# A change to a kernel

A Trainium2 kernel in Tile. Each change is traced through the code before it is run; then its result is given, and at the end why.

## The inputs

From the reference program:

~~~python
D_MODEL = 2048
BATCH = 1
SEQ = 256
DEPTH = 2
GRID_W = 64
N_BRANCH = 4
BRANCH_W = D_MODEL // N_BRANCH
SHORT_CONV = 3
HEAD_DIM = 64
N_Q_HEADS = BRANCH_W // HEAD_DIM
N_KV_HEADS = 2
KV_W = N_KV_HEADS * HEAD_DIM
Q_BLOCK = 128
ROPE_THETA = 10000.0
RWKV_N = 64
RWKV_H = BRANCH_W // RWKV_N
DECAY_LORA = 96
ICLR_LORA = 96
LONG_CONV = 31
RMS_EPS = 1e-6
GN_EPS = 64e-5
LN_EPS = 1e-5
SPLIT_SIZES = (
    BRANCH_W, BRANCH_W, BRANCH_W, BRANCH_W,
    BRANCH_W, KV_W, KV_W, BRANCH_W,
    BRANCH_W, BRANCH_W, BRANCH_W, BRANCH_W,
    BRANCH_W, BRANCH_W, BRANCH_W,
    N_BRANCH * D_MODEL,
)
P_IN = 13 * BRANCH_W + 2 * KV_W + N_BRANCH * D_MODEL
kernel_name = "bidir_parallel_hybrid_conv_gqa_rwkv7_conformer"
_first_inputs = setup_inputs
_narrow_inputs = setup_inputs
~~~

The reference program's inputs, by name, type and shape:

~~~text
x: float32 [1, 256, 2048]
norm_g: float32 [2, 2048]
w_in: float32 [2, 2048, 15104]
b_gate: float32 [2, 4, 2048]
conv_a_w: float32 [2, 3, 512]
q_norm_g: float32 [2, 64]
k_norm_g: float32 [2, 64]
w0: float32 [2, 2, 512]
w_lora_a: float32 [2, 2, 2048, 96]
w_lora_b: float32 [2, 2, 96, 512]
a0: float32 [2, 2, 512]
a_lora_a: float32 [2, 2, 2048, 96]
a_lora_b: float32 [2, 2, 96, 512]
mu_rkv: float32 [2, 2, 3, 512]
k_k: float32 [2, 512]
k_a: float32 [2, 512]
r_k: float32 [2, 8, 64]
gn_g: float32 [2, 512]
gn_b: float32 [2, 512]
dw_w: float32 [2, 31, 512]
dw_b: float32 [2, 512]
ln_g: float32 [2, 512]
ln_b: float32 [2, 512]
w_branch: float32 [2, 4, 512, 2048]
w_out: float32 [2, 2048, 2048]
final_norm_g: float32 [2048]
~~~

## The kernel

This version passes the check below. Parts that the changes do not touch are left out, as marked.

~~~python
import math
from contextlib import ExitStack, contextmanager
import numpy as np
import concourse.bass as bass
import concourse.tile as tile
from concourse import mybir
from concourse._compat import with_exitstack
F32 = mybir.dt.float32
F32R = mybir.dt.float32r
AF = mybir.ActivationFunctionType
ALU = mybir.AluOpType
AX = mybir.AxisListType
PSUM = bass.MemoryType.PSUM
DRAM = bass.MemoryType.DRAM
P = 128
D = 2048
S = 256
DEPTH = 2
W = 512
KT = D // P
NT = W // P
CH = 64
NCH = S // CH
LORA = 96
DECAY = math.exp(-0.5)
PAR = {}
# ... lines 27 to 32 left out
NPAR = _n
CST = {}
# ... lines 35 to 40 left out
NCST = _n
NKEEP = CST["bdones"]
C_A, C_B, C_C, C_D = 0, 2048, 2048 + 1280, 2048 + 1280 + 2048
C_G = 13 * W + 256
# ... lines 45 to 52 left out
    def hp(base, i):
        return [base + i * 64 + j for j in range(64)] + [base + (i + 4) * 64 + j for j in range(64)]
# ... lines 55 to 68 left out
TILES = tile_order()
SP, DVE, ACT = mybir.EngineType.SP, mybir.EngineType.DVE, mybir.EngineType.Activation
BR_ORDER = (0, 1, 3, 2)
def stream_order():
    t = lambda *names: [("B",) + x[:2] for n in names for x in TILES if x[0] in n]
    m = lambda br: [("M", br, g) for g in range(8)]
    return ([("L", j, 0) for j in range(3)] + t(("c_k", "c_r", "c_v"), ("k", "v"),
                                                ("q", "b_z", "a_cg", "a_x", "a_bg", "a_z"), ("d_gate", "d_val"))
            + [x for y in zip(m(0), m(1)) for x in y] + t(("d_z",)) + m(3) + t(("c_z",)) + m(2) + [("O", 0, g) for g in range(8)])
STREAM = stream_order()
NCHUNK = sum({"L": 2, "B": 2, "M": 5, "O": 4}[x[0]] for x in STREAM)
class Arena:
    U = 32
    def __init__(self, ap, words):
        self.ap, self.n = ap, words // self.U
        self.when = np.zeros(self.n)
        self.used = np.zeros(self.n, bool)
        self.live = {}
        self.peak = 0
    def get(self, words, keep=False, take=True, now=0.0):
        m = -(-words // self.U)
        best = None
        i = 0
        while i < self.n:
            if self.used[i]:
                i += 1
                continue
            e = i
            while e < self.n and not self.used[e]:
                e += 1
            if e - i >= m:
# ... lines 100 to 104 left out
        if best is None:
            if not take:
                return False
            raise MemoryError(f"arena: {words} words asked, {(~self.used).sum() * self.U} free, live "
                              + str(sorted(v[1] * self.U for v in self.live.values())))
        j = best[1]
        if not take:
            return True
        self.used[j:j + m] = True
        self.peak = max(self.peak, int(self.used.sum()) * self.U * 4)
        return j, m
    def free(self):
        return int((~self.used).sum()) * self.U
    def put(self, j, m, when):
        self.used[j:j + m] = False
        self.when[j:j + m] = when
class Side:
    def __init__(self, gen, at, lead):
        self.gen, self.at, self.lead, self.alive = gen, at, lead, True
        self.due = self.want = self.net = 0
        self.purse = self
class Engine:
    def __init__(self, k, name):
        self.k, self.name, self.real = k, name, getattr(k.tc.nc, name)
    def __getattr__(self, op):
        f = getattr(self.real, op)
        def call(out, *args, **kw):
# ... lines 132 to 147 left out
            else:
# ... lines 149 to 151 left out
                if self.name in k.clk:
                    start = max(k.clk[self.name], k.now)
                    k.clk[self.name] = start + cost
                    if k.rushing:
                        start = k.next[self.name] = max(k.next[self.name], k.now + k.BUSY)
                        k.next[self.name] += cost
# ... lines 158 to 163 left out
    def __init__(self, k):
        for n in ("tensor", "vector", "scalar", "gpsimd", "sync"):
            setattr(self, n, Engine(k, n))
class Kern:
    AHEAD = 3
    FAR = 1
    INFL = 1.05
    RAW = 9
    BUSY = 1.2
    SLACK = 0.4
    OVER = 1.5
    MM = -1.0
    RUN = 1056
    MC = -0.7
    PM = -1.5
    HP = -2.5
    LN = -3.6
    LEAD = 1.7
    TWAIT = 24.0
    XSTEP = 1.0
    PARTS = 1
    LATE = 3.0
    LEAD_A = 2.0
    LEAD_B = 1.8
    LEAD_D = 1.4
    TAP = 1.0
    DMA = 2.5
    SLABS = 9
    ARENA = (32 + 474 + 32 + 8 - 8 + 16 - 64 + 128 + 16 + 6 - 88 - 16 - 8 - 16 - 32 * FAR - 32 * PARTS - 16) * 32
    def __init__(self, ctx, tc, io):
        self.tc, self.io = tc, io
        self.now = self.due = self.landed = 0.0
        self.clk = {"vector": 0.0, "scalar": 0.0}
        self.ring = [0.0] * 4
        self.rushing = False
        self.next = dict(self.clk)
        self.nc = Clocked(self)
        pool = lambda name, space=None: ctx.enter_context(
            tc.tile_pool(name=name, bufs=1, space=space) if space else tc.tile_pool(name=name, bufs=1))
        self.cst = pool("cst")
        self.wp = pool("wp")
        self.sp = pool("sp")
        self.ps = pool("ps", PSUM)
        self.dr = pool("dr", DRAM)
        self.n = 0
        self.side = []
        self.cur = None
        self.arena = Arena(self.cst.tile([P, self.ARENA], F32, name="arena"), self.ARENA)
    def a(self, shape, keep=False):
        words = int(np.prod(shape[1:]))
        if self.cur is None:
            t = self.now
            while not self.arena.get(words, keep, False) and self.now < t + 50:
                self.now += 0.2
                self.pump()
        j, m = self.arena.get(words, keep, now=self.now)
        purse = self.cur.purse if self.cur else None
        if purse:
            purse.net += m * Arena.U
        ap = self.arena.ap[:, j * Arena.U:j * Arena.U + words]
        if len(shape) > 2:
            names = "abcd"[:len(shape) - 1]
            ap = ap.rearrange(f"p ({' '.join(names)}) -> p {' '.join(names)}",
                              **{k: v for k, v in zip(names, shape[1:])})
        self.arena.live[id(ap)] = (ap, m, purse, j)
        return ap
    def room(self, words):
        e = self.cur
        e.want, e.net = 0, 0
        while (self.arena.free() < words + 640 + sum(max(0, x.want - x.net) for x in self.side)
               or not self.arena.get(min(words, self.RUN), take=False)):
            yield 0.4
        e.want = words
    def f(self, *aps):
        for ap in aps:
            _, m, purse, j = self.arena.live.pop(id(ap))
            self.arena.put(j, m, max(self.now, self.due, self.landed + 3.0, *self.clk.values()) + self.OVER)
            if purse:
                purse.net -= m * Arena.U
    def slab(self, shape, dt=F32):
        self.n += 1
        return self.sp.tile(shape, dt, tag="slab", bufs=self.SLABS, name=f"slab_{self.n}")
    def scratch(self, shape):
        self.n += 1
        return self.dr.tile(shape, F32, name=f"scratch_{self.n}")
    def a1(self):
        return self.a([P, S])
    def psum(self, tag, bufs):
        self.n += 1
        return self.ps.tile([P, 512], F32, tag=tag, bufs=bufs, name=f"{tag}_{self.n}")
    def pside(self):
        self.ring = self.ring[1:] + [self.now + 1.5]
        return self.psum("sd", 4)
    def add(self, gen, lead=None):
        e = Side(gen, self.now, lead or self.LEAD)
        if self.cur:
            e.purse = self.cur.purse
        self.side.append(e)
        return e
    @contextmanager
    def rush(self):
        self.rushing = True
        with self.tc.high_priority():
            yield
        self.rushing = False
    def step(self, e):
        self.due = max(self.now, e.due)
        self.landed = 0.0
        self.cur = e
        c = next(e.gen, None)
        self.cur = None
        e.due = max(self.due, self.landed)
        if c is None:
            e.alive = False
            self.side.remove(e)
        else:
            e.at = self.now + c if c > 0 else e.due - c if c < 0 else e.due + self.SLACK
    def pump(self):
        for e in list(self.side):
            if e.at <= self.now and max(self.clk.values()) - self.now < e.lead and self.ring[-3] <= self.now:
                self.step(e)
    def drain(self, e):
        t = self.now
        e.lead = max(e.lead, self.LATE)
        while e.alive:
            if self.now > t + 300:
                raise RuntimeError(f"{e.gen.__name__} is stuck: {self.arena.free()} words free, "
                                   f"{[(x.gen.__name__, x.want, x.net, x.at) for x in self.side]}")
            self.now += 0.2
            self.pump()
    def consts(self):
        nc = self.nc
        self.c = self.cst.tile([P, NKEEP], F32, name="consts")
        k = lambda n, w: self.c[:, CST[n]:CST[n] + w]
        self.ident, self.ones = k("ident", P), k("ones", P)
        self.cos, self.sin = k("cos", S), k("sin", S)
        self.mlow, self.mup, self.scan, self.i64 = k("mlow", CH), k("mup", CH), k("scan", S), k("i64", CH)
        self.cen = k("cen", P)
        self.par = []
        for l in range(DEPTH):
            t = self.cst.tile([P, NPAR], F32, name=f"par{l}")
            self.par.append(t)
        e = self.cst.tile([P, 4], F32, name="eps")
        for i, v in enumerate((1e-6, 64e-5, 1e-5)):
            nc.gpsimd.memset(e[:, i:i + 1], v)
        self.e_rms, self.e_gn, self.e_ln = (e[:, i:i + 1] for i in range(3))
        def zeros(name, shape):
            t = self.cst.tile(shape, F32, name=name)
            nc.gpsimd.memset(t, 0.0)
            return t
        self.bd = {n: [zeros(f"bd{n}{i}", [P, *shape]) for i in range(m)] for n, m, shape in
                   (("T", 1, (NT * NCH, P)), ("X", 1, (NT * NCH, 32)), ("K", 1, (NCH, P)), ("E", 2, (4, 2, P)), ("M", 2, (2, P)), ("R", 2, (2, P)))}
        self.kz = zeros("kz", [P, 2, S])
        self.bdS = [zeros(f"bdS{i}", [P, P]) for i in range(4)]
        self.nS = 0
        self.rd = self.cst.tile([P, NT, NCH, CH], F32, name="rd")
    def pc(self, name, i=0):
        o = PAR[name] + i
        return self.par[self.l][:, o:o + 1]
    def stream(self):
        for l in range(DEPTH):
            for j in range(NCHUNK):
                yield self.io["w"][l, j]
    def wtile(self, tag, bufs, dt=F32):
        self.n += 1
        return self.wp.tile([P, 1024], dt, tag=tag, bufs=bufs, name=f"{tag}_{self.n}")
    def load(self):
        src = next(self.src, None)
        if src is None:
            return False
        raw = self.wtile("raw", 3 + self.FAR)
        with self.tc.high_priority():
            self.nc.sync.dma_start(raw, src)
        self.raws.append(raw)
        return True
    def fetch(self):
        nc = self.nc
        while len(self.raws) < 1 + self.FAR and self.load():
            pass
        if not self.raws:
            return False
        raw = self.raws.pop(0)
        hi = self.wtile("hi", 3, F32R)
        with self.tc.high_priority():
            nc.scalar.activation(hi, raw, AF.Copy)
        self.ready.append([hi, None, raw])
# ... lines 350 to 352 left out
    def low(self, w):
        if w[1] is None:
            w[1] = self.wtile("lo", 2, F32R)
            with self.tc.high_priority():
                self.nc.vector.tensor_tensor(w[1], w[2], w[0].bitcast(F32), ALU.subtract)
    def chunk(self):
        while len(self.ready) < self.AHEAD and self.fetch():
            pass
        w = self.ready.pop(0)
        self.low(w)
        if self.ready:
            self.low(self.ready[0])
        return w[:2]
    def passes(self, o, w, xs, first, last):
        nc = self.nc
        hi, lo = w
        for i, (c, x) in enumerate(xs):
            nc.tensor.matmul(o, hi[:, c * P:(c + 1) * P], x[:, 0, :], start=first and i == 0, stop=False)
            nc.tensor.matmul(o, hi[:, c * P:(c + 1) * P], x[:, 1, :], start=False, stop=False)
            self.pump()
        for i, (c, x) in enumerate(xs):
            nc.tensor.matmul(o, lo[:, c * P:(c + 1) * P], x[:, 0, :], start=False, stop=last and i == len(xs) - 1)
            self.pump()
    def wide(self, o, w, xs, first, last):
        nc = self.nc
        hi, lo = w
        for i, (c, x) in enumerate(xs):
            nc.tensor.matmul(o, hi[:, c * P:(c + 1) * P], x, start=first and i == 0, stop=False)
            self.pump()
        for i, (c, x) in enumerate(xs):
            nc.tensor.matmul(o[:, 0], lo[:, c * P:(c + 1) * P], x[:, 0, :], start=False, stop=last and i == len(xs) - 1)
            self.pump()
    def tile_b(self, src):
        self.tiles += 1
        o = self.psum(*(("mb", 1) if self.tiles == 4 else ("mg", 3))).rearrange("p (a t) -> p a t", a=2)
        for j in range(2):
            w = self.chunk()
            self.wide(o, w, [(k % 8, src[k // 4][:, k % 4]) for k in range(j * 8, j * 8 + 8)], j == 0, j == 1)
        return o
    def tile_branch(self, y):
        ps = self.psum("mb", 1)
        w = self.chunk()
        for j in range(2):
            self.passes(ps[:, j * S:(j + 1) * S], w, [(j * NT + k, y[:, k]) for k in range(NT)], True, True)
        return ps.rearrange("p (j t) -> p j t", j=2)
    def whole(self, out, ps):
        nc = self.nc
        with self.tc.high_priority():
            nc.scalar.activation(out, ps[:, 1], AF.Copy)
            nc.vector.tensor_tensor(out, ps[:, 0], out, ALU.add)
        return out
    def operand(self):
        return self.slab([P, 4, 2, S], F32R)
    def split(self, hi, lo, src, scale=1.0):
        nc = self.nc
        nc.scalar.activation(hi, src, AF.Copy, scale=scale)
        nc.vector.scalar_tensor_tensor(lo, src, scale, hi.bitcast(F32), ALU.mult, ALU.subtract)
    def new_rstd(self, sums):
        self.rbc = self.a([P, S], True)
        self.rsqrt(sums, 1.0 / D, self.e_rms, self.rbc)
    def first_x(self):
        nc = self.nc
        self.l = 0
        self.rstd = None
        self.xT = [self.operand() for _ in range(4)]
        self.xs = [self.a([P, 4, S], True) for _ in range(4)]
        with self.tc.high_priority(), self.tc.manual_schedule(engines={SP, ACT, DVE}):
            nc.scalar.preload_act_table_set("natural_log")
            self.load()
            nc.sync.dma_start(self.par[0], self.io["par"][0])
            for g in range(4):
                nc.sync.dma_start(self.xs[g], self.io["xT"][:, 4 * g:4 * g + 4, :])
                if g == 1:
                    self.load()
            self.load()
            nc.sync.dma_start(self.c, self.io["cst"][:, :NKEEP])
            self.load()
            nc.sync.dma_start(self.par[1], self.io["par"][1])
            self.fetch()
            sq = None
            for g, xt in enumerate(self.xs):
                for j in range(4):
                    self.split(self.xT[g][:, j, 0, :], self.xT[g][:, j, 1, :], xt[:, j], self.pc("norm_g", 4 * g + j))
                if g == 1:
                    self.fetch()
            for g, xt in enumerate(self.xs):
                s = self.a([P, 4, S])
                nc.scalar.activation(s, xt, AF.Square)
                if g == 0:
                    sq = s
                    self.fetch()
                else:
                    nc.vector.tensor_tensor(sq, sq, s, ALU.add)
                    self.f(s)
            nc.vector.tensor_tensor(sq[:, 0:2], sq[:, 0:2], sq[:, 2:4], ALU.add)
            nc.vector.tensor_tensor(sq[:, 0], sq[:, 0], sq[:, 1], ALU.add)
            sums = self.pside()[:, :S]
            nc.tensor.matmul(sums, self.ones, sq[:, 0], start=True, stop=True)
            self.new_rstd(sums)
            self.f(sq)
    def late_rstd(self, sq):
        yield 5.0
        sums = self.pside()[:, :S]
        self.nc.tensor.matmul(sums, self.ones, sq[:, 0], start=True, stop=True)
        self.new_rstd(sums)
        self.f(sq)
    def normalise(self, h):
        nc = self.nc
        while self.rstd and self.rstd.alive:
            yield 0.3
        for x in self.xs:
# ... lines 464 to 476 left out
    def evac(self, out, ps):
        self.whole(out, ps)
        if self.raw and self.rstd:
            self.drain(self.rstd)
        if self.raw:
            self.nc.vector.tensor_tensor(out, out, self.rbc, ALU.mult)
    def silu2(self, z):
        nc = self.nc
        s, y = self.a([P, S], True), self.a1()
        self.whole(y, z)
        nc.scalar.activation(s, y, AF.Tanh, scale=0.5)
        nc.vector.scalar_tensor_tensor(s, s, 1.0, y, ALU.add, ALU.mult)
        self.f(y)
        return s
    def finish(self, ys, i, y):
        self.split(ys[:, i, 0, :], ys[:, i, 1, :], y)
    def rsqrt(self, ps, scale, eps, out, made=None):
        nc = self.nc
        def after(i, prev, kind):
            self.tc.add_manual_dep(i.ins, prev.ins.name, mybir.DependencyInfo(kind, mybir.DependencyReason.DATA),
                                   reason="tables")
            return i
        sync, order = mybir.DependencyClass.Sync, mybir.DependencyClass.NoSync
        with self.tc.high_priority():
            if made:
                i = after(nc.scalar.preload_act_table_set("natural_log"), made, sync)
            ln = nc.scalar.activation(out, ps, AF.Ln, scale=scale, bias=eps)
            if made:
                after(ln, i, order)
            i = after(nc.scalar.preload_act_table_set("exp_and_others"), ln, order)
            after(nc.scalar.activation(out, out, AF.Exp, scale=-0.5), i, order)
    def branch_a(self, ys, i, u, bg, z):
        nc = self.nc
        yield from self.room(256)
        y = self.a1()
        w = [self.pc("conv_a", j * NT + i) for j in range(3)]
        nc.vector.tensor_scalar(y, u[:, 0:S], w[0], None, ALU.mult)
        nc.vector.scalar_tensor_tensor(y, u[:, 1:S + 1], w[1], y, ALU.mult, ALU.add)
        nc.vector.scalar_tensor_tensor(y, u[:, 2:S + 2], w[2], y, ALU.mult, ALU.add)
        self.f(u)
        yield 0.9
        nc.vector.tensor_tensor(y, y, bg, ALU.mult)
        nc.vector.tensor_tensor(y, y, z, ALU.mult)
        self.finish(ys, i, y)
        self.f(bg, z, y)
        yield 1.1
    def parts(self, x):
        self.n += 1
        n = int(np.prod(x.shape[1:]))
        t = self.wp.tile([P, 2, 512], F32R, tag="part", bufs=self.PARTS, name=f"part_{self.n}")
        hi, lo = t[:, 0, :n], t[:, 1, :n]
        view = lambda a: a.rearrange("p (a t) -> p a t", a=x.shape[1]) if len(x.shape) > 2 else a
        self.nc.scalar.activation(view(hi), x, AF.Copy)
        self.nc.vector.tensor_tensor(view(lo), x, view(hi).bitcast(F32), ALU.subtract)
        return hi, lo
    def exact(self, ps, stationary, parts):
        hi, lo = parts
        self.nc.tensor.matmul(ps, stationary, hi, start=True, stop=False)
        return self.nc.tensor.matmul(ps, stationary, lo, start=False, stop=True)
    def head_rstd(self, x):
        nc = self.nc
        out = self.a1()
        nc.scalar.activation(out, x, AF.Square)
        parts = self.parts(out)
        yield self.HP
        ps = self.pside()[:, :S]
        self.rsqrt(ps, 1.0 / 64, self.e_rms, out, self.exact(ps, self.bdr, parts))
        yield 0
        return out
    def norm_rope(self, x, rs, g, dst):
        nc = self.nc
        xn = self.a1()
        nc.vector.scalar_tensor_tensor(xn, x, g, rs, ALU.mult, ALU.mult)
        t = self.a1()
        nc.vector.tensor_tensor(t, xn, self.cos, ALU.mult)
        parts = self.parts(xn)
        yield self.HP
        ps = self.pside()
        self.exact(ps[:, :S], self.permr, parts)
        nc.vector.tensor_tensor(xn, ps[:, :S], self.sin, ALU.mult)
        for sl, d in dst:
            nc.vector.tensor_tensor(d, t[sl], xn[sl], ALU.add)
        self.f(t, xn)
        yield self.MM
    def branch_b(self, k, v, qz):
        nc = self.nc
        lo, hi = slice(0, 64), slice(64, 128)
        rs = yield from self.head_rstd(k)
        kz = self.kz
        yield from self.norm_rope(k, rs, self.pc("kg"), [(lo, kz[lo, 0, :]), (hi, kz[hi, 1, :])])
        vt = self.a1()
        ps = self.pside()
# ... lines 569 to 573 left out
        for i in range(NT):
            while len(qz) <= i:
                yield 0.5
            q, bz = qz[i]
            if i == 0:
                ys = self.ys[1] = self.operand()
            yield from self.room(2400)
            rs = yield from self.head_rstd(q)
            qr = self.a1()
            yield from self.norm_rope(q, rs, self.pc("qg"), [(slice(0, P), qr)])
            self.f(q, rs)
            pt = self.a([P, 2, 2, S])
# ... lines 586 to 622 left out
            nc.vector.tensor_tensor(bz, ps[:, :S], bz, ALU.mult)
            self.finish(ys, i, bz)
            self.f(bz)
            yield 0.5
        self.f(vt)
    def conv_d(self, acc, i, u):
        nc = self.nc
        w = lambda j: self.pc("dw_w", j * NT + i)
        a = acc[:, i]
        nc.vector.tensor_scalar(a, u[:, 0:S], w(0), self.dwb2[:, i:i + 1], ALU.mult, ALU.add)
        for j in range(1, 31):
            nc.vector.scalar_tensor_tensor(a, u[:, j:j + S], w(j), a, ALU.mult, ALU.add)
            yield self.TAP
        self.f(u)
    def branch_d(self, acc, convs, dz):
        nc = self.nc
        for i in range(NT):
            while len(convs) <= i:
                yield 0.5
            yield from convs[i]
        while self.merged < 1:
            yield 0.5
        ys = self.ys[3] = self.operand()
        yield 0
        sq = self.a([P, 2, S])
        nc.vector.tensor_tensor(sq[:, 0:2], acc[:, 0:2], acc[:, 2:4], ALU.add)
        nc.vector.tensor_tensor(sq[:, 0], sq[:, 0], sq[:, 1], ALU.add)
        yield self.LN
        ps = self.pside()
        nc.tensor.matmul(ps[:, :S], self.ones, sq[:, 0], start=True, stop=True)
        for i in range(NT):
            nc.vector.scalar_tensor_tensor(acc[:, i], ps[:, :S], -1.0 / W, acc[:, i], ALU.mult, ALU.add)
            nc.scalar.activation(sq[:, int(i > 0)], acc[:, i], AF.Square)
            if i:
                nc.vector.tensor_tensor(sq[:, 0], sq[:, 0], sq[:, 1], ALU.add)
        yield self.LN
        ps = self.pside()
        made = nc.tensor.matmul(ps[:, :S], self.ones, sq[:, 0], start=True, stop=True)
        self.f(sq)
        rs = self.a1()
        self.rsqrt(ps[:, :S], 0.25 / W, self.e_ln, rs, made)
        yield 0
        for i in range(NT):
            while len(dz) <= i:
                yield 0.5
            x = self.a1()
            nc.vector.scalar_tensor_tensor(x, acc[:, i], 0.5, rs, ALU.mult, ALU.mult)
            nc.scalar.activation(x, x, AF.Identity, scale=self.pc("ln_g", i), bias=self.pc("ln_b", i))
            t = self.a1()
            nc.scalar.activation(t, x, AF.Tanh, scale=0.5)
            yield 0
            nc.vector.scalar_tensor_tensor(x, t, 1.0, x, ALU.add, ALU.mult)
            self.f(t)
            nc.vector.scalar_tensor_tensor(x, x, 0.5, dz[i], ALU.mult, ALU.mult)
            self.finish(ys, i, x)
            self.f(x, dz[i])
            yield 1.0
        self.f(rs, acc)
    def rwkv(self, rkv, tl, cz):
        nc = self.nc
        lo, hi = slice(0, 64), slice(64, 128)
        v4 = lambda x: x.rearrange("p (c t) -> p c t", c=NCH)
        ysum = self.a([P, NT, S], True)
        l = self.l
        for d in range(2):
            kb = self.slab([P, NT, NCH, 2, CH])
            rd = self.rd
            dend = self.a([P, NT, NCH], True)
            gs = self.slab([P, NT, NCH, P])
            av2 = self.slab([P, 2, NT, S])
            al, vv = av2[:, 0], av2[:, 1]
            scr = self.scratch([P, NT * NCH, CH])
            flip = lambda x: x[:, ::-1] if d else x
            for p0 in range(0, NT, 2):
                pp = slice(p0, p0 + 2)
                v5 = lambda x: x.rearrange("p a (c t) -> p a c t", c=NCH)
                while self.cv < p0 + 1:
                    yield 0.5
                yield from self.room(3136)
                lbs = []
                for i in range(2):
                    lb = self.a([P, 2, P])
                    nc.gpsimd.dma_start(lb[:LORA], self.io["lorab"][l, d, :, :, (p0 + i) * P:(p0 + i + 1) * P])
                    lbs.append(lb)
                yield 0.3
                r2, k2 = self.a([P, 2, S]), self.a([P, 2, S])
                v2 = vv[:, pp]
                for i in range(2):
                    df = self.a([P, 3, S])
                    for j in range(3):
                        u = rkv[j][:, p0 + i]
                        prv = u[:, S + 1:1:-1] if d else u[:, 0:S]
                        nc.scalar.activation(df[:, j], prv, AF.Copy, scale=self.pc("mu", (d * 3 + j) * NT + p0 + i))
                    yield 0
                    for j, m in enumerate((r2, k2, v2)):
                        u = rkv[j][:, p0 + i]
                        cur = u[:, S:0:-1] if d else u[:, 1:S + 1]
                        o = (d * 3 + j) * NT + p0 + i
                        nc.vector.scalar_tensor_tensor(m[:, i], cur, self.omu[:, o:o + 1], df[:, j], ALU.mult, ALU.add)
                    self.f(df)
                    yield 0.4
                sg, ai = self.a([P, 2, S]), self.a([P, 2, S])
                rs = self.a([P, 2, S])
                for i in range(2):
                    nc.scalar.activation(rs[:, i], k2[:, i], AF.Square, scale=self.pc("k_k", p0 + i))
                yield 0
                for i in range(2):
                    p, lb = p0 + i, lbs[i]
                    ps = self.pside()
                    for j in range(2):
                        nc.tensor.matmul(ps[:, j * S:(j + 1) * S], lb[:LORA, j], tl[j][d][:LORA], start=True, stop=True)
                    self.f(lb)
                    nc.scalar.activation(flip(sg[:, i]), ps[:, :S], AF.Tanh, scale=0.5, bias=self.w0h[:, d * NT + p:d * NT + p + 1])
                    nc.scalar.activation(flip(ai[:, i]), ps[:, S:], AF.Tanh, scale=0.5, bias=self.a0h[:, d * NT + p:d * NT + p + 1])
                    yield 0.8
                parts = self.parts(rs)
                yield self.PM
                ps = self.pside()
                self.exact(ps, self.bdr, parts)
                made = nc.vector.tensor_scalar(rs, ps.rearrange("p (a t) -> p a t", a=2), 1e-24, None, ALU.max)
                self.rsqrt(rs, 1.0, 0.0, rs, made)
                yield 0.8
                nc.vector.tensor_scalar(sg, sg, 0.5, 0.5, ALU.mult, ALU.add)
                for i in range(2):
                    nc.vector.tensor_tensor_scan(sg[:, i], self.scan, sg[:, i], 0.0, ALU.mult, ALU.add)
                pi = self.a([P, 2, NCH, CH + 1])
                nc.vector.memset(pi[:, :, :, 0:1], 1.0)
                nc.scalar.activation(pi[:, :, :, 1:], v5(sg), AF.Exp, scale=-DECAY)
                pv = sg
                nc.scalar.activation(pv, sg, AF.Exp, scale=DECAY)
                yield 1.0
                for i in range(2):
                    nc.vector.scalar_tensor_tensor(rs[:, i], k2[:, i], self.pc("k_k", p0 + i), rs[:, i], ALU.mult, ALU.mult)
                yield 0.6
                nc.vector.scalar_tensor_tensor(v5(al[:, pp]), v5(rs), -1.0, pi[:, :, :, :CH], ALU.mult, ALU.mult)
                nc.vector.scalar_tensor_tensor(rs, ai, 1.0, rs, ALU.add, ALU.mult)
                yield 1.0
                nc.vector.scalar_tensor_tensor(kb[:, pp, :, 1], v5(rs), 0.5, v5(pv), ALU.mult, ALU.mult)
# ... lines 761 to 763 left out
                yield 1.0
                nc.vector.scalar_tensor_tensor(ai, ai, 1.0, k2, ALU.add, ALU.mult)
                self.f(k2)
                nc.vector.tensor_tensor(kb[:, pp, :, 0], v5(ai), v5(pv), ALU.mult)
                self.f(pv)
                yield 1.0
                nc.vector.tensor_tensor(rd[:, pp], v5(r2), pi[:, :, :, 1:], ALU.mult)
                for i in range(2):
                    nc.vector.scalar_tensor_tensor(r2[:, i], r2[:, i], self.pc("r_k", p0 + i), ai[:, i], ALU.mult, ALU.mult)
                self.f(ai)
                yield 1.0
                nc.scalar.activation(dend[:, pp], pi[:, :, :, CH], AF.Copy)
                self.f(pi)
                yield 0
                parts = self.parts(r2)
                yield self.PM
                ps = self.pside()
                self.exact(ps, self.bdr, parts)
                ps2 = ps.rearrange("p (a t) -> p a t", a=2)
                if d == 0:
                    nc.vector.tensor_tensor(ysum[:, pp], ps2, v2, ALU.mult)
                else:
                    nc.vector.tensor_tensor(r2, ps2, v2, ALU.mult)
                    nc.vector.tensor_tensor(ysum[:, pp], ysum[:, pp], r2[:, :, ::-1], ALU.add)
                self.f(r2)
                for p in (p0, p0 + 1):
                    bd = self.bd["K"][0]
# ... lines 791 to 794 left out
                    ps4 = v4(ps)
                    for c in range(NCH):
                        nc.tensor.matmul(ps4[:, c], bd[:, c], kb[:, p, c],
                                         start=True, stop=True)
                    nc.vector.tensor_tensor(gs[:, p, :, 0:CH], ps4[:, :, 0:CH],
                                            self.mlow[:, None, :].to_broadcast([P, NCH, CH]), ALU.mult)
                    nc.scalar.activation(gs[:, p, :, CH:], ps4[:, :, CH:], AF.Copy)
                    nc.gpsimd.dma_start(scr[:, p * NCH:(p + 1) * NCH], gs[:, p, :, CH:])
                    yield 0.8
            self.f(tl[0][d], tl[1][d])
            if d == 1:
                self.f(*rkv)
            self.cur.want = 0
            yield 4.0
            yield from self.room(2304)
            mb = self.a([P, 32, 32])
            for h in range(2):
                for b in range(2):
                    q0, r0 = (h * 2 + b) * 16, h * 64 + b * 32
                    nc.gpsimd.dma_start(mb[q0:q0 + 16], scr[r0:r0 + 32, :, b * 32:b * 32 + 32].rearrange("r n c -> n r c"))
            xi = self.a([P, 32, 32])
            nc.gpsimd.memset(xi[:64], 0.0)
            nc.gpsimd.memset(xi[:64].rearrange("p a b -> p (a b)")[:, ::33], 1.0)
            yield 6.0
            for j in range(31):
                n, m = 31 - j, j + 1
# ... lines 821 to 832 left out
            self.f(xi, xt)
            self.cur.want = 0
            yield from self.room(1500)
            bd = self.bd
            ready = []
# ... lines 838 to 840 left out
            for p in range(NT):
# ... lines 842 to 844 left out
                s0 = None
                while len(ready) <= p:
                    yield 0.3
                bdt = bd["T"][0][:, p * NCH:(p + 1) * NCH]
                for half in range(2):
                    while pre.alive:
                        yield 0.3
                    ex, mk, w = out.pop()
# ... lines 853 to 857 left out
                    def mm2(lhs, rhs, c0=0):
                        ps = self.pside()
                        for c in range(c0, 2):
                            a, b = cols[c]
                            self.blocks(ps[:, a:b], lhs(c), rhs[:, a:b], True, True)
                        return ps
                    j3 = self.a([P, w])
                    with self.rush():
                        nc.scalar.activation(j3, mm2(lambda c: bdt[:, 2 * half + c], qq[:, 0])[:, :w], AF.Copy)
                    yield 0
                    hs = self.a([P, 2, P])
                    c0 = int(first)
                    ps = mm2(lambda c: ex[:, 3, c], j3, c0)[:, :2 * P].rearrange("p (c n) -> p c n", c=2)
                    with self.rush():
                        nc.vector.tensor_tensor(hs[:, c0:, 0:CH], ps[:, c0:, 0:CH], rd[:, p, 2 * half + c0:2 * half + 2], ALU.add)
                        nc.vector.tensor_tensor(hs[:, c0, CH:], ps[:, c0, CH:], self.i64, ALU.add)
                    ls = self.a([P, w])
                    with self.rush():
                        nc.vector.tensor_tensor(ls, mm2(lambda c: mk[:, c], j3)[:, :w], qq[:, 1, :w], ALU.add)
                    self.f(j3)
                    yield 0
                    for c in range(2):
                        a, b = cols[c]
                        ps = self.pside()
                        self.blocks(ps[:, :b - a], ex[:, 2, c], ls[:, a:b], True, s0 is None)
                        if s0 is not None:
                            self.blocks(ps[:, :b - a], s0, hs[:, c, :b - a], False, True)
                            self.f(s0)
                        t0 = P * half + CH * c
                        if b - a == P:
                            bs = self.bdS[self.nS % 4]
                            self.nS += 1
                            with self.rush():
                                nc.scalar.activation(bs[lo, 0:CH], ps[lo, CH:P], AF.Copy)
                                nc.scalar.activation(bs[hi, CH:P], ps[hi, CH:P], AF.Copy)
                        nc.scalar.activation(y[:, t0:t0 + CH], ps[:, 0:CH], AF.Copy)
                        yield 0
                        if b - a == P:
                            ps = self.pside()
                            nc.tensor.transpose(ps[:, :P], bs, self.ident)
                            s0 = self.a([P, P])
                            with self.rush():
                                nc.scalar.activation(s0, ps[:, :P], AF.Copy, scale=dend[:, p, 2 * half + c:2 * half + c + 1])
                            yield 0
                    self.f(hs, ls)
                if p % 2 == 0:
                    continue
                sq = self.a([P, 2, S])
                nc.scalar.activation(sq, y2, AF.Square)
                parts = self.parts(sq)
                yield self.PM
                ps = self.pside()
                made = self.exact(ps, self.bdr, parts)
                self.rsqrt(ps.rearrange("p (a t) -> p a t", a=2), 1.0 / 64, self.e_gn, sq, made)
                yield 0
                nc.vector.tensor_tensor(y2, y2, sq, ALU.mult)
                self.f(sq)
                yield 0.6
                for i in range(2):
                    nc.vector.scalar_tensor_tensor(ysum[:, p - 1 + i], flip(y2[:, i]), self.pc("gn_g", p - 1 + i),
                                                   ysum[:, p - 1 + i], ALU.mult, ALU.add)
                self.f(y2)
                yield 0.4
            self.f(dend)
            self.cur.want = 0
        while self.merged < 2:
            yield 0.5
        ys = self.operand()
        for i in range(NT):
            while len(cz) <= i:
                yield 0.5
            nc.vector.scalar_tensor_tensor(cz[i], ysum[:, i], self.gnb2[:, i:i + 1], cz[i], ALU.add, ALU.mult)
            self.finish(ys, i, cz[i])
            self.f(cz[i])
            yield 0.4
        self.f(ysum)
        self.ys[2] = ys
    def blocks(self, o, w, x, start, stop):
        self.nc.tensor.matmul(o, w, x, start=start, stop=stop)
    def inverses(self, bd, gs, scr, ready):
# ... lines 938 to 947 left out
        t = bd["T"][0]
        n = NT * NCH
        w1 = self.a([P, n, 32])
        ps = self.pside().rearrange("p (c n) -> p c n", c=n)
        for c in range(n):
            for h in range(2):
                hs = slice(h * 64, h * 64 + 64)
                nc.tensor.matmul(ps[h * 64:h * 64 + 32, c], gs[hs, c // NCH, c % NCH, CH:CH + 32], xt[hs, c], start=True, stop=True)
        for h in range(2):
            nc.scalar.activation(w1[h * 64:h * 64 + 32], ps[h * 64:h * 64 + 32], AF.Copy)
# ... lines 958 to 969 left out
    def chunks(self, n, out, bd, al, vv, kb, gs, rd):
# ... lines 971 to 994 left out
        for c in range(2):
            nc.tensor.transpose(ps4[:, c], kc(c), self.ident)
        nc.tensor.matmul(ps4[:, 2], vv[:, p, ts], self.cen, start=True, stop=True)
        nc.tensor.transpose(ps4[:, 3], al[:, p, ts], self.ident)
        for h, (dst, cols) in enumerate(((lo, slice(0, CH)), (hi, slice(CH, P)))):
            for j, src in enumerate((hi, lo)):
                nc.scalar.activation(ex[dst, j, :, CH:], ps4[src, 0:2, cols], AF.Copy)
            for c, src in enumerate((lo, hi)):
                nc.scalar.activation(ex[dst, 2:4, c, cols], ps4[src, 2:4, cols], AF.Copy)
            if h == 0:
                yield 0.6
        out.append((ex, mk, w))
        yield self.PM
    def layer(self, l):
        nc, io = self.nc, self.io
        self.l = l
        par = lambda n, w: self.par[l][:, PAR[n]:PAR[n] + w]
        self.n += 1
        dv = self.cst.tile([P, 24 + 8 + 8 + 4 + 4 + 4], F32, name=f"derived{l}")
        self.omu, self.w0h, self.a0h, self.kah, self.dwb2, self.gnb2 = (
            dv[:, a:b] for a, b in ((0, 24), (24, 32), (32, 40), (40, 44), (44, 48), (48, 52)))
        bg = self.cst.tile([P, 4 * KT], F32, name=f"b_gate{l}")
        nc.vector.tensor_scalar(bg, par("b_gate", 4 * KT), 0.5, None, ALU.mult)
        self.bgh, self.fng = bg, par("fng", KT)
        nc.vector.tensor_scalar(self.omu, par("mu", 24), -1.0, 1.0, ALU.mult, ALU.add)
        for o, n, w, f in ((self.w0h, "w0", 8, 0.5), (self.a0h, "a0", 8, 0.5), (self.kah, "k_a", 4, 0.5),
                           (self.dwb2, "dw_b", 4, 2.0), (self.gnb2, "gn_b", 4, 2.0)):
            nc.vector.tensor_scalar(o, par(n, w), f, None, ALU.mult)
        lt = [self.a([P, S], True) for _ in range(4)]
        tl = [[lt[0], lt[1]], [lt[3], lt[2]]]
        rkv = [self.a([P, NT, S + 2], True) for _ in range(3)]
        for u in rkv:
            nc.vector.memset(u[:, :, 0:1], 0.0)
            nc.vector.memset(u[:, :, S + 1:S + 2], 0.0)
        if l == 0:
            t = self.a([P, 2, P])
            nc.sync.dma_start(t, io["cst"][:, NKEEP:].rearrange("p (a n) -> p a n", a=2))
            rounded = self.cst.tile([P, 2, P], F32R, name="rounded")
            nc.scalar.activation(rounded, t, AF.Copy)
            self.f(t)
            self.bdr, self.permr = rounded[:, 0], rounded[:, 1]
        self.ys = [None] * 4
        self.merged = 0
        got = {}
        gens = [[] for _ in range(4)]
        acc = [None] * 8
        mT = []
        self.raw, self.hk = True, 0
        h = [self.operand() for _ in range(4)]
        norm = self.add(self.normalise(h))
        for n, (kind, a, i) in enumerate(STREAM):
            if n == self.RAW:
                self.drain(norm)
                self.f(self.rbc)
                self.raw, self.xT = False, h
            if kind == "L":
                ps = self.tile_b(self.xT)
                self.evac(lt[a], ps)
                nc.gpsimd.dma_start(lt[3][a * (P - LORA):(a + 1) * (P - LORA)], lt[a][LORA:])
                if a < 2:
                    nc.scalar.activation(lt[a][:LORA], lt[a][:LORA], AF.Tanh)
            elif kind == "B":
                self.tile_in(a, i, self.tile_b(self.xT), got, gens, rkv, tl)
            elif kind == "M":
                self.merge(l, a, i, acc, mT, gens[a])
                self.merged += i == 7
        self.project(l, mT)
    def tile_in(self, name, i, ps, got, gens, rkv, tl):
# ... lines 1063 to 1086 left out
        elif name == "a_z":
            if i == 0:
                self.ys[0] = self.operand()
            gens[0].append(self.add(self.branch_a(self.ys[0], i, got.pop("a_u"), got.pop("a_bg"), self.silu2(ps)), self.LEAD_A))
        elif name == "d_gate":
            got[name] = self.a([P, S], True)
# ... lines 1093 to 1110 left out
    def merge(self, l, br, g, acc, mT, gens):
# ... lines 1112 to 1118 left out
        for e in gens:
            self.drain(e)
        psb = self.tile_branch(self.ys[br])
        if first:
            acc[g] = self.a([P, 2, S], True)
        with self.tc.high_priority():
            nc.vector.scalar_tensor_tensor(acc[g] if first else z, z, 1.0, psb, ALU.add, ALU.mult)
        if not first:
            nc.vector.tensor_tensor(acc[g], acc[g], z, ALU.add)
        self.f(z)
        if last:
            if g % 2 == 0:
                mT.append(self.operand())
            m, j = mT[-1], g % 2 * 2
            with self.tc.high_priority():
                self.split(m[:, j:j + 2, 0, :], m[:, j:j + 2, 1, :], acc[g], 0.25)
            self.f(acc[g])
    def project(self, l, mT):
# ... lines 1137 to 1139 left out
        if not last:
            self.x1 = self.dr.tile([P, KT, S], F32, name=f"x{l}")
            self.l = l + 1
        xT, xs, sq = [], [], None
        for g in range(8):
# ... lines 1145 to 1148 left out
            if g < 7:
# ... lines 1150 to 1156 left out
                else:
                    nc.vector.tensor_tensor(sq, sq, s, ALU.add)
                    self.f(s)
            elif not last:
                for j in range(2):
                    ps = self.tile_b(mT)
# ... lines 1163 to 1170 left out
            else:
# ... lines 1172 to 1174 left out
                for j in range(2):
# ... lines 1176 to 1179 left out
                    if j == 0:
                        nc.tensor.matmul(sums, self.ones, sq[:, 0], start=True, stop=False)
                for j in range(2):
                    nc.tensor.matmul(sums, self.ones, s[:, j], start=False, stop=j == 1)
                self.f(s)
            xs.append(xr)
# ... lines 1186 to 1190 left out
            if g % 2 == 0:
                xT.append(self.operand())
            for j in range(2):
                k = 2 * g + j
                self.split(xT[-1][:, k % 4, 0, :], xT[-1][:, k % 4, 1, :], xr[:, j], self.pc("norm_g", k))
        self.xT, self.xs = xT, xs
        if not last:
            return
        self.new_rstd(sums)
        self.f(sq)
        for g in range(8):
            e = nc.gpsimd if g in (3, 6) else nc.vector
            e.tensor_tensor(xs[g], xs[g], self.rbc[:, None, :].to_broadcast([P, 2, S]), ALU.mult)
            (nc.sync if g % 2 else nc.scalar).dma_start(io["out"][:, 2 * g:2 * g + 2], xs[g])
    def run(self):
        self.src = self.stream()
        self.ready, self.raws = [], []
        self.tiles = 0
        self.consts()
        self.first_x()
        with self.tc.manual_schedule(engines={mybir.EngineType.PE}):
            for l in range(DEPTH):
                self.layer(l)
@with_exitstack
def build(ctx: ExitStack, tc: tile.TileContext, io):
    Kern(ctx, tc, io).run()
def constants():
    c = np.zeros((P, NCST), np.float32)
    def put(name, a):
        c[:, CST[name]:CST[name] + a.shape[1]] = a
    i = np.arange(P)
    put("ident", np.eye(P))
    put("bdones", (i[:, None] // 64 == i[None, :] // 64) * 1.0)
# ... lines 1224 to 1247 left out
def pack(inp):
# ... lines 1249 to 1251 left out
    def put(l, name, a):
        a = a.reshape(-1, P)
        par[l, :, PAR[name]:PAR[name] + a.shape[0]] = a.T
# ... lines 1255 to 1269 left out
    def tiles(mat):
        n = mat.shape[1] // P
        return mat.reshape(2, 8, P, n, P).transpose(3, 0, 2, 1, 4).reshape(2 * n, P, 1024)
    for l in range(DEPTH):
        n = 0
        wl, al = f["w_lora_a"][l], f["a_lora_a"][l]
        R = P - LORA
# ... lines 1277 to 1306 left out
def kernel(**inputs):
    import concourse.bacc as _bacc
    import concourse.tile as _tile
    from concourse.bass_utils import run_bass_kernel_spmd as _run
    nc = _bacc.Bacc("TRN2", target_bir_lowering=False, num_devices=1)
    arrays = pack(inputs)
    io = {k: nc.dram_tensor(k, v.shape, mybir.dt.from_np(v.dtype), kind="ExternalInput").ap() for k, v in arrays.items()}
    io["out"] = nc.dram_tensor("out_0_dram", (P, KT, S), F32, kind="ExternalOutput").ap()
    with _tile.TileContext(nc, schedule_with_timeline_sim=True) as tc:
        build(tc, io)
    r = _run(nc, [arrays], core_ids=[0])
# ... lines 1318 to 1320 left out
~~~

## The check

Each version is built for the chip and then run in the instruction-level simulator with its race detector on. The run must end, and the outputs must be finite and agree with the reference within bounds. A version can fail by a data race, a semaphore race, a deadlock, NaN or inf, wrong values, a read of memory that it has not written, or a refusal by the build. The simulator fills memory that was never written with NaN and refuses most reads of bytes that still belong to an earlier tile. Tile gives a tile its slot at its first write; tiles of one tag take their slots in the order in which the code first writes them, while other ready work may be reordered; a deadlock over slots is found when the kernel is built.

## Change 1, to the kernel above

~~~diff
--- before.py
+++ after.py
@@ -195,7 +195,7 @@
         self.now = self.due = self.landed = 0.0
         self.clk = {"vector": 0.0, "scalar": 0.0}
         self.ring = [0.0] * 4
-        self.rushing = False
+        self.rushing = self.held = False
         self.next = dict(self.clk)
         self.nc = Clocked(self)
         pool = lambda name, space=None: ctx.enter_context(
@@ -520,6 +520,10 @@
         self.finish(ys, i, y)
         self.f(bg, z, y)
         yield 1.1
+    def alone(self):
+        while self.held:
+            yield 0.2
+        self.held = True
     def parts(self, x):
         self.n += 1
         n = int(np.prod(x.shape[1:]))
@@ -531,14 +535,16 @@
         return hi, lo
     def exact(self, ps, stationary, parts):
         hi, lo = parts
+        self.held = False
         self.nc.tensor.matmul(ps, stationary, hi, start=True, stop=False)
         return self.nc.tensor.matmul(ps, stationary, lo, start=False, stop=True)
     def head_rstd(self, x):
         nc = self.nc
         out = self.a1()
         nc.scalar.activation(out, x, AF.Square)
+        yield from self.alone()
         parts = self.parts(out)
-        yield self.HP
+        yield 2 * self.HP
         ps = self.pside()[:, :S]
         self.rsqrt(ps, 1.0 / 64, self.e_rms, out, self.exact(ps, self.bdr, parts))
         yield 0
@@ -549,6 +555,7 @@
         nc.vector.scalar_tensor_tensor(xn, x, g, rs, ALU.mult, ALU.mult)
         t = self.a1()
         nc.vector.tensor_tensor(t, xn, self.cos, ALU.mult)
+        yield from self.alone()
         parts = self.parts(xn)
         yield self.HP
         ps = self.pside()
@@ -640,14 +647,13 @@
             while len(convs) <= i:
                 yield 0.5
             yield from convs[i]
-        while self.merged < 1:
+        while not self.lull:
             yield 0.5
-        ys = self.ys[3] = self.operand()
-        yield 0
+        yield from self.room(800)
         sq = self.a([P, 2, S])
         nc.vector.tensor_tensor(sq[:, 0:2], acc[:, 0:2], acc[:, 2:4], ALU.add)
         nc.vector.tensor_tensor(sq[:, 0], sq[:, 0], sq[:, 1], ALU.add)
-        yield self.LN
+        yield 2 * self.LN
         ps = self.pside()
         nc.tensor.matmul(ps[:, :S], self.ones, sq[:, 0], start=True, stop=True)
         for i in range(NT):
@@ -661,6 +667,10 @@
         self.f(sq)
         rs = self.a1()
         self.rsqrt(ps[:, :S], 0.25 / W, self.e_ln, rs, made)
+        while self.merged < 1:
+            yield 0.5
+        ys = self.ys[3] = self.operand()
+        self.cur.want = 0
         yield 0
         for i in range(NT):
             while len(dz) <= i:
@@ -699,9 +709,10 @@
                 while self.cv < p0 + 1:
                     yield 0.5
                 yield from self.room(3136)
+                buf = self.a([P, 2 * NCH * (CH + 1)])
                 lbs = []
                 for i in range(2):
-                    lb = self.a([P, 2, P])
+                    lb = buf[:, i * 2 * P:(i + 1) * 2 * P].rearrange("p (j n) -> p j n", j=2)
                     nc.gpsimd.dma_start(lb[:LORA], self.io["lorab"][l, d, :, :, (p0 + i) * P:(p0 + i + 1) * P])
                     lbs.append(lb)
                 yield 0.3
@@ -731,10 +742,10 @@
                     ps = self.pside()
                     for j in range(2):
                         nc.tensor.matmul(ps[:, j * S:(j + 1) * S], lb[:LORA, j], tl[j][d][:LORA], start=True, stop=True)
-                    self.f(lb)
                     nc.scalar.activation(flip(sg[:, i]), ps[:, :S], AF.Tanh, scale=0.5, bias=self.w0h[:, d * NT + p:d * NT + p + 1])
                     nc.scalar.activation(flip(ai[:, i]), ps[:, S:], AF.Tanh, scale=0.5, bias=self.a0h[:, d * NT + p:d * NT + p + 1])
                     yield 0.8
+                yield from self.alone()
                 parts = self.parts(rs)
                 yield self.PM
                 ps = self.pside()
@@ -745,7 +756,7 @@
                 nc.vector.tensor_scalar(sg, sg, 0.5, 0.5, ALU.mult, ALU.add)
                 for i in range(2):
                     nc.vector.tensor_tensor_scan(sg[:, i], self.scan, sg[:, i], 0.0, ALU.mult, ALU.add)
-                pi = self.a([P, 2, NCH, CH + 1])
+                pi = buf.rearrange("p (a c t) -> p a c t", a=2, c=NCH)
                 nc.vector.memset(pi[:, :, :, 0:1], 1.0)
                 nc.scalar.activation(pi[:, :, :, 1:], v5(sg), AF.Exp, scale=-DECAY)
                 pv = sg
@@ -773,8 +784,9 @@
                 self.f(ai)
                 yield 1.0
                 nc.scalar.activation(dend[:, pp], pi[:, :, :, CH], AF.Copy)
-                self.f(pi)
+                self.f(buf)
                 yield 0
+                yield from self.alone()
                 parts = self.parts(r2)
                 yield self.PM
                 ps = self.pside()
@@ -805,6 +817,7 @@
             if d == 1:
                 self.f(*rkv)
             self.cur.want = 0
+            self.lull = d == 1
             yield 4.0
             yield from self.room(2304)
             mb = self.a([P, 32, 32])
@@ -904,6 +917,7 @@
                     continue
                 sq = self.a([P, 2, S])
                 nc.scalar.activation(sq, y2, AF.Square)
+                yield from self.alone()
                 parts = self.parts(sq)
                 yield self.PM
                 ps = self.pside()
@@ -1004,7 +1018,7 @@
             if h == 0:
                 yield 0.6
         out.append((ex, mk, w))
-        yield self.PM
+        yield self.HP
     def layer(self, l):
         nc, io = self.nc, self.io
         self.l = l
@@ -1035,6 +1049,7 @@
             self.bdr, self.permr = rounded[:, 0], rounded[:, 1]
         self.ys = [None] * 4
         self.merged = 0
+        self.lull = False
         got = {}
         gens = [[] for _ in range(4)]
         acc = [None] * 8
@@ -1208,7 +1223,7 @@
         self.tiles = 0
         self.consts()
         self.first_x()
-        with self.tc.manual_schedule(engines={mybir.EngineType.PE}):
+        with self.tc.manual_schedule(engines={mybir.EngineType.PE, ACT, DVE}):
             for l in range(DEPTH):
                 self.layer(l)
 @with_exitstack
~~~

### Trace

1. Hunks in order.
- a. `__init__`: new flag `held`.
- b. `alone()`: a build-time lock; `exact` clears it. Tag "part", `bufs=PARTS=1`.
- c. `head_rstd`, `norm_rope` and three places in `rwkv`: `alone()` before `parts`; `head_rstd` yields `2*HP`.
- d. `branch_d`: statistics start on `lull`; `room(800)`; `ys[3] = operand()` (tag "slab", 9 slots) moves behind `rsqrt`; `want = 0`.
- e. `rwkv`: arena block `buf` holds both `lb` and later `pi`; `f(lb)` goes, `f(pi)` becomes `f(buf)`.
- f. `lull = d == 1` in `rwkv`, reset in `layer`; `chunks` yields `HP`.
- g. `manual_schedule` gains ACT and DVE beside PE.

2. `buf` sizes. `2*NCH*(CH+1)` = 2·4·65 = 520 words, 17 arena units. `lb` for i=0 is words 0..255, for i=1 words 256..511, inside 520. `pi` is (a=2, c=4, t=65) = 520 words. Before: 256+256 early and 520 later, so the peak does not grow. `self.f` pops `id(ap)`; `buf` is the object that `a()` registered, and each of the four trips (d=0,1; p0=0,2) allocates it once and frees it once. The views `lb` and `pi` are never freed.

3. Is `lb` overwritten while still needed? The DMA writes `lb[:LORA]`, partitions 0..95. The four matmuls `lb[:LORA, j]` read only those partitions, in the loop that precedes `parts(rs)`. `memset(pi[:, :, :, 0:1], 1.0)` hits words 0, 65, ..., 455, and the `Exp` fills the rest on all 128 partitions, so `pi` is completely written before its first read. `lb` is not read after that. The write-after-read also has a data chain: matmul to `ps`, `Tanh` into `sg`, the scan, then `Exp` into `pi`. The memset has no such chain and relies on Tile's tracking inside the single tile "arena", the same tracking that guarded freed `lb` words against their next owner. On DVE it also follows `tensor_scalar(sg, sg, ...)`, which waits for both `Tanh`, hence for all four matmuls. DVE is a strict FIFO by the Trainium skill, "PSUM — Partial Sum Buffer". Operands keep their engines and memories. Closed.

4. The lock. `step` runs one generator at a time, and no yield lies between `self.held = True` and `parts`. Each of the five printed `parts` calls has `alone()` in front and reaches `exact` after one timed yield. The holder waits on no condition, and `pump` admits it once the clocks fall under `e.lead`. The instruction sequence for "part" becomes write A, matmuls A, write B. With one slot and ACT in code order this is needed: a write B ahead of matmuls A would be harmless only if PE reaches A without ACT. The lock removes the question. `held` is False at the end of each layer, because every taker calls `exact`.

5. Does `branch_d` finish at build time? `lull` turns true after the p0 loop of d=1 and stays true until `layer`. STREAM: "d_gate", "d_val", merges 0 and 1 interleaved, "d_z", then m(3), which drains `branch_d`. `self.merged += i == 7` gives 1 after m(0,7) and 2 after m(1,7), so `merged < 1` is already false there. `drain` pumps all side generators, so `rwkv` advances to `lull` without needing "c_z". d=1's preparation follows all of d=0's scan; `drain` raises after 300 time units. The printed yields per pass are tens of units (31 inversion steps, 4×2 chunk trips), and the passing code runs the same work before m(2). The total cannot be formed, since `inverses` and `chunks` are partly left out.

6. Arena room. `branch_d` reserves 800 words: `sq` takes 512 and is freed before `rs` takes 256. `room` asks for 800+640 plus others' outstanding wants. At `lull`, `rwkv` has just freed `rkv`, 3·4·258 = 3096 words, and `tl`, 512 words, and set `want = 0`; it yields 4.0 before `room(2304)`. `branch_d` polls every 0.5, so it normally gets in first. `self.cur.want = 0` after `operand()` drops the reservation; if `merged` is still 0, `want` 800 against `net` 256 costs `rwkv` 544 words until m(0,7). `acc` (1024 words) now lives longer, beside eight merge accumulators of 512 words. ARENA = (32+474+32+8−8+16−64+128+16+6−88−16−8−16−32−32−16)·32 = 432·32 = 13824 words. Live at m(3): 4096 accumulators, 1024 `acc`, 1024 `dz`, 1024 `ysum`, and up to 3096+1024 for `rkv` and `lt`: 11288. `room(3136)` needs 3776 free, and 13824−11288 = 2536. So if d=1's preparation were still pending at that point with `tl[..][0]` counted, the build would stick; with the 512 words of d=0's `tl` freed, 3048 remains, still short.

7. Is that state reached? In the old code `branch_d` could finish and free `acc` and `dz` without `rwkv`; now it waits for `lull`, so the dependency is new. It bites only if `rwkv` has not entered its last `room(3136)` before the accumulators and `dz` are all live. `rwkv` starts near stream item 3–15; about 33 further tiles (two chunks each) and 16 merges (five chunks each) pass before "d_z". The name and placement of `lull` ahead of the `merged < 1` wait show the statistics are placed before m(0,7) in the normal timeline. The clock costs are in `call`, left out, so the margin is not computable; this stays a possible refusal, not a certain one.

8. Slab slots. Nine slots. During merges: `h` 4, `kb`, `gs`, `av2` 3, `ys[0]`, `ys[1]`: 9. `ys[3]` is created only after `merged >= 1`, when all readers of `ys[0]` are already in the code, so its first write in `finish` waits for earlier instructions only. That write additionally needs `dz`, after m(1,7). The guard was moved, not lost. d=1's `kb`, `gs`, `av2` are created after d=0's last readers. `self.ys[3]` is set before `tile_branch` reads it, as `merge` drains first.

9. ACT and DVE in code order. Data dependencies always point to earlier code, so a cycle needs a slot whose release lies later in the code. "sd", 4 slots: in `branch_d` the `ps` readers come before the next yield; `made` is read by `rsqrt` before the new `merged` wait. In `head_rstd`, `norm_rope` and `mm2` the reads also sit in the same step. "part": step 4. "hi", 3 slots: `chunk` fills `ready` to 3 and pops one; the fetch for chunk n+2 takes chunk n−1's slot, whose matmuls are already written. "lo", 2 slots: `low(ready[0])` for n+1 takes n−1's. "raw", 4 slots: released by `low`, written earlier. "mg"/"mb": evacuated right after `tile_b`; `merge` and `tile_in` are partly left out. No printed slot wait points forward.

10. `rsqrt`'s manual edges (`made`, preload, `Ln`, preload, `Exp`) follow code order, so fixed ACT order does not conflict with them; the `made` edge is a Sync one onto PE or DVE and still needs its wait. The changed yields only move instructions in time; values are untouched.

11. Weighing. No certain fault appears. The riskiest new access is the memset and `Exp` into `pi` over `lb`, closed by `tensor_scalar(sg, sg, 0.5, 0.5, ...)` ahead of them. Possible faults: a build-time stall from `while not self.lull` under arena pressure (step 7), then a slot cycle in left-out lines under fixed ACT and DVE order. The version is expected to pass.

Verdict before the run: it passes the check (chance of passing: 66 in 100).

### Result

The version passed the check. It also gave the right result on a Trainium2 chip.

## Why change 1 passed

A near version deadlocked:

~~~text
DeadlockException: Deadlock detected!
Tile raw_191_1419 (needed by I-1420, InstDMACopy from kernel.py::161) is waiting for a slot of tag 'raw' of pool 'wp' (bufs=4); all of that tag's slots are held by raw_169_1286, raw_174_1317, raw_183_1361, raw_187_1389.
Tile part_182_1353 (needed by I-1354, InstActivation from kernel.py::161) is waiting for a slot of tag 'part' of pool 'wp' (bufs=1); all of that tag's slots are held by part_181_1345.
If the tiles on a line above must be live at the same time, raise bufs= for their tag or give some of them another tag.
  line 1320, in kernel: with _tile.TileContext(nc, schedule_with_timeline_sim=True) as tc:
~~~

From that version to this one:

~~~diff
--- before.py
+++ after.py
@@ -196,5 +196,5 @@
         self.clk = {"vector": 0.0, "scalar": 0.0}
         self.ring = [0.0] * 4
-        self.rushing = False
+        self.rushing = self.held = False
         self.next = dict(self.clk)
         self.nc = Clocked(self)
@@ -521,4 +521,8 @@
         self.f(bg, z, y)
         yield 1.1
+    def alone(self):
+        while self.held:
+            yield 0.2
+        self.held = True
     def parts(self, x):
         self.n += 1
@@ -532,4 +536,5 @@
     def exact(self, ps, stationary, parts):
         hi, lo = parts
+        self.held = False
         self.nc.tensor.matmul(ps, stationary, hi, start=True, stop=False)
         return self.nc.tensor.matmul(ps, stationary, lo, start=False, stop=True)
@@ -538,4 +543,5 @@
         out = self.a1()
         nc.scalar.activation(out, x, AF.Square)
+        yield from self.alone()
         parts = self.parts(out)
         yield 2 * self.HP
@@ -550,4 +556,5 @@
         t = self.a1()
         nc.vector.tensor_tensor(t, xn, self.cos, ALU.mult)
+        yield from self.alone()
         parts = self.parts(xn)
         yield self.HP
@@ -739,4 +746,5 @@
                     nc.scalar.activation(flip(ai[:, i]), ps[:, S:], AF.Tanh, scale=0.5, bias=self.a0h[:, d * NT + p:d * NT + p + 1])
                     yield 0.8
+                yield from self.alone()
                 parts = self.parts(rs)
                 yield self.PM
@@ -779,4 +787,5 @@
                 self.f(buf)
                 yield 0
+                yield from self.alone()
                 parts = self.parts(r2)
                 yield self.PM
@@ -909,4 +918,5 @@
                 sq = self.a([P, 2, S])
                 nc.scalar.activation(sq, y2, AF.Square)
+                yield from self.alone()
                 parts = self.parts(sq)
                 yield self.PM
~~~

The weak place is tag "part": `PARTS = 1` gives it one slot, `parts` fills it on ACT and DVE, and only the two matmuls of `exact`, written one yield later, release it. During that yield another side generator can call `parts`.

The near version's message shows this: `part_182_1353`, needed by the activation I-1354, waits for the slot held by `part_181_1345`. The consecutive counters mean two `parts` calls with no counted tile between them; which callers is not named.

The rule comes from the code and the message: under `manual_schedule(engines={mybir.EngineType.PE, ACT, DVE})` the waiting activation blocks what follows it on ACT, and its subtraction blocks DVE. Likely a weight-stream matmul ahead of `exact` on PE needed a `hi` copy or a `low` subtraction queued behind them. That fits the other line: "raw" tiles are freed by those two reads, so `raw_191_1419` finds all four slots held.

The same `parts` and `exact` stand in the original kernel. There only PE was held in code order across the layers, so ACT and DVE could likely run the weight work past a waiting `parts`.

Here `yield from self.alone()` precedes all five printed `parts` calls, and `self.held = False` stands in `exact`, with no yield before its matmuls. Every new "part" tile therefore waits only on matmuls already written.

The trace in hindsight. Step 4 decided it, with step 9: the lock puts the matmuls of one "part" tile ahead of the next write, which is what the near version lacked. Step 9's "No printed slot wait points forward" is too wide: in `chunks` a `yield 0.6` stands between the two groups of reads of `ps4`, and the line that gives `ps4` its tag is left out.

The result settles both open doubts for this build: `while not self.lull` did not stall under arena pressure (steps 5 to 7), and the left-out lines hold no slot cycle under fixed ACT and DVE order (step 9).

Step 7 rested on a guess from the placement of `lull` and on the left-out `call`, `tile_in` and `tile_order`; step 5 on `inverses` and `chunks`; step 9's "mg"/"mb" line on `merge` and `tile_in`. Step 11 named `pi` over `lb` as riskiest; the near version carries those lines too and failed on "part".

To carry over. When a change adds engines to `manual_schedule`, check for each tag those engines write, above all one with a single slot, that the readers of the tile holding the slot are written in the code before the next tile's first write. Look hardest where a generator yields between the write and the last read.
